# A change to a kernel

A Trainium2 kernel in raw Bass. Each change is traced through the code before it is run; then its result is given, and at the end why.

## The inputs

From the reference program:

~~~python
D_MODEL = 1024
BATCH = 1
SEQ = 512
DEPTH = 2
DEC_BATCH = 8
DEC_SEQ = 4
PAST_LEN = 256
PAGE_SIZE = 128
N_EVEN = (DEPTH + 1) // 2
N_ODD = DEPTH // 2
RET_HEADS = 4
RET_DK = 128
RET_DV = 128
RET_CHUNK = 128
RET_THETA = 10000.0
SG_GROUPS = 4
SG_CH = 128
SG_CHUNK = 128
RET_W = RET_HEADS * RET_DK
SG_W = SG_GROUPS * SG_CH
EVEN_IN = 4 * RET_W + 2 * SG_W
EVEN_OUT = RET_HEADS * RET_DV + SG_W
NSA_HEADS = 16
NSA_KV = 4
HEAD_DIM = D_MODEL // NSA_HEADS
NSA_REP = NSA_HEADS // NSA_KV
NSA_Q_W = NSA_HEADS * HEAD_DIM
NSA_KV_W = 6 * NSA_KV * HEAD_DIM
ODD_IN = NSA_Q_W + NSA_KV_W + 3 * NSA_HEADS
CMP_LEN = 32
CMP_STRIDE = 16
SEL_BLK = 64
SEL_TOPK = 16
SEL_QBLK = 64
WINDOW = 512
WIN_BLK = 128
ROPE_DIM = HEAD_DIM // 4
ROPE_THETA = 500000.0
ATTN_SCALE = HEAD_DIM ** -0.5
D_FF = ((8 * D_MODEL // 3 + 127) // 128) * 128
CONV_W = 3
EPS = 1e-6
NEG = -1e30
FORCE = 1e9
kernel_name = 'retnet_gmlp_nsa_convffn_hybrid_step'
~~~

The reference program's inputs, by name, type and shape:

~~~text
x_prompt: float32 [1, 512, 1024]
x_sample: float32 [8, 4, 1024]
state_ret: float32 [1, 8, 4, 128, 128]
cache_cmp: float32 [1, 20, 128, 2, 4, 64]
cache_sel: float32 [1, 20, 128, 2, 4, 64]
state_win: float32 [1, 8, 256, 2, 4, 64]
state_ffn: float32 [2, 8, 2, 5632]
page_table: int32 [8, 2]
norm_mix_pre: float32 [2, 1024]
norm_mix_post: float32 [2, 1024]
norm_ffn_pre: float32 [2, 1024]
norm_ffn_post: float32 [2, 1024]
e_w_in: float32 [1, 1024, 3072]
e_w_out: float32 [1, 1024, 1024]
e_sg_ln_g: float32 [1, 512]
e_sg_ln_b: float32 [1, 512]
e_sg_w: float32 [1, 4, 128, 128]
e_sg_b: float32 [1, 4, 128]
o_w_in: float32 [1, 1024, 2608]
o_w_out: float32 [1, 1024, 1024]
o_pe_k: float32 [1, 32, 64]
o_pe_v: float32 [1, 32, 64]
o_phi_k: float32 [1, 32, 64, 64]
o_phi_v: float32 [1, 32, 64, 64]
f_w_in: float32 [2, 1024, 5632]
f_conv_w: float32 [2, 3, 5632]
f_conv_b: float32 [2, 5632]
f_w_out: float32 [2, 2816, 1024]
~~~

## The kernel

This version passes the check below. Parts that the changes do not touch are left out, as marked.

~~~python
from contextlib import ExitStack
import numpy as np
import concourse.bass as bass
from concourse import mybir
F32 = mybir.dt.float32
F32R = mybir.dt.float32r
ALU = mybir.AluOpType
ACT = mybir.ActivationFunctionType
AX_X = mybir.AxisListType.X
P = 128
D = 1024
DC = D // P
SEQ, DB, DS = 512, 8, 4
NS = DB * DS
# ... lines 15 to 17 left out
NT = 1 + SEQ // P
# ... lines 19 to 21 left out
G, R, HD = 4, 4, 64
# ... lines 23 to 26 left out
NCP = (SEQ - 32) // 16 + 1
# ... lines 28 to 34 left out
UNIT = 2048
# ... lines 36 to 38 left out
def tile_start(t):
    return 0 if t == 0 else NS + P * (t - 1)
def shape_constants():
# ... lines 42 to 90 left out
    for j in range(2):
        pj[:, j] = ((i // 64) == j)[:, None]
    c["pair_of"] = pj.reshape(P, -1)
# ... lines 94 to 102 stand in the diff
            for i in range(FH):
                units.append(("ffn_in", layer, (half, i), 2))
# ... lines 105 to 111 stand in the diff
UNITS = unit_plan()
FIRST_CHUNK = [sum(u[3] for u in UNITS[:n]) for n in range(len(UNITS) + 1)]
# ... lines 114 to 121 stand in the diff
    def __call__(self, ins, sem=None):
        sem = self.chain if sem is None else sem
        self.count[id(sem)] = self.count.get(id(sem), 0) + 1
        ins.then_inc(sem, 1)
        self.last = (sem, self.count[id(sem)])
    def wait(self):
        self.eng.wait_ge(*self.last)
def build_program(nc, a, o):
    with ExitStack() as ctx:
# ... lines 131 to 149 left out
        raw = sb("raw", [P, 2, UNIT])
        wH, wL = sb("wH", [P, 2, UNIT], F32R), sb("wL", [P, 2, UNIT], F32R)
# ... lines 152 to 180 left out
        vN, svn = sb("vN", [P, NT, 512]), sb("svn", [P, NT, 512])
# ... lines 182 to 202 left out
        xsE = sb("xsE", [P, DC, NS], at=st_at)
# ... lines 204 to 219 left out
        qN = sb("qN", [P, NT, D])
        KV_AT = place["at"]
        kvN, gN = sb("kvN", [P, NT, 3 * 512]), sb("gN", [P, NT, 48])
        cosO, sinO, rt = sb("cosO", [P, NT, 8]), sb("sinO", [P, NT, 8]), sb("rt", [P, 4, NT * 32])
        kcP, vcP, vcPt = sb("kcP", [P, 2, NCP]), sb("vcP", [NCP, 2, P]), sb("vcPt", [P, 2, NCP])
# ... lines 225 to 234 left out
        xsO = sb("xsO", [P, DC, NS], at=R0 + 87808)
# ... lines 236 to 256 left out
        gemm = [ctx.enter_context(nc.psum_tensor(f"gemm{n}", [P, 2, 512], F32)) for n in range(2)]
        misc = ctx.enter_context(nc.psum_tensor("misc", [P, 4, 512], F32))
        b4, b5, b6, b7 = (misc[:, n, :] for n in range(4))
        scratch = nc.dram_tensor("gate_scratch", (NS, 16, 3), F32).ap()
        POOLED = (1, 3, 5)
        def chunk_added(eng, post, m):
            if m in POOLED:
# ... lines 264 to 275 stand in the diff
            return ap.rearrange("p (a b) -> p a b", a=4)
        raw_ready = [sem("raw_ready0"), sem("raw_ready1")]
        hi_ready, lo_ready = sem("hi_ready"), sem("lo_ready")
        gemm_done = sem("gemm_done")
        evacuated = [sem("evacuated0"), sem("evacuated1")]
        phase = sem("phase")
        h_hi, h_ready, ht_ready = sem("h_hi"), sem("h_ready"), sem("ht_ready")
# ... lines 283 to 285 left out
        pe_c, act_c, dve_c, pool_c = sem("pe_chain"), sem("act_chain"), sem("dve_chain"), sem("pool_chain")
        loads, x_in = sem("first_loads"), sem("x_in")
        ident_in = sem("ident_in")
# ... lines 289 to 294 stand in the diff
        cmp_done, cmp_ev, vct_turned = sem("cmp_done"), sem("cmp_ev"), sem("vct_turned")
        e_in = sem("e_in")
        gate_turned, gate_ready, gates_s, gates_sev = sem("gate_turned"), sem("gate_ready"), sem("gates_s"), sem("gates_sev")
# ... lines 298 to 312 left out
        o_in, trig_in, o_ropes = sem("o_in"), sem("trig_in"), sem("o_ropes")
        cp_turned, cp_ev, cp_done, cp_set, vp_turned = (sem("cp_turned"), sem("cp_ev"), sem("cp_done"), sem("cp_set"),
                                                               sem("vp_turned"))
# ... lines 316 to 339 left out
        def meet(eng, order, n):
            order(eng.drain(), phase)
            if eng is nc.gpsimd:
                eng.wait_ge(phase, N_BAR * (n + 1))
        PAGES_AT = {3: (0,), 4: (1,), 5: (2,), 6: (3, 4), 7: (5, 6)}
# ... lines 345 to 352 stand in the diff
            src = gemm[1][half, :, :].rearrange("p a (b j g r n) -> p (a b) j g r n", b=4, j=2, g=2, n=DS)
            def dst(h):
                return h[half, 4 * j:4 * j + 4, 0:NS].rearrange("p r (b n) -> p r b n", b=DB)
            return dst, src[:, :, j, g2, 0:R, :].rearrange("p b r n -> p r b n")
# ... lines 357 to 369 left out
        def unit_source(u):
            kind, layer, n, _ = UNITS[u]
            s = u % 2
            if kind == "odd_out":
                w = a["o_w_out"][0].rearrange("(j g r d) n -> j g d r n", j=2, g=2, r=R)
                for j in range(2):
# ... lines 376 to 381 stand in the diff
            elif kind == "odd_in":
                width = 48 if n == 10 else 256
                yield (raw[:, s, :].rearrange("p (k n) -> p k n", k=DC)[:, :, 0:width],
                       a["o_w_in"][0][:, 256 * n:256 * n + width].rearrange("(k p) n -> p k n", p=P))
        def unit_view(t, u):
            kind, _, n, _ = UNITS[u]
# ... lines 388 to 408 left out
        def _(sp):
            sp.dma_start(ident[:, :], a["ident"]).then_inc(ident_in, 16)
            sp.dma_start(xin[0:NS, 0, :], a["x_sample"].rearrange("b s d -> (b s) d")).then_inc(x_in, 16)
            for n in range(2):
                sp.dma_start(xin[:, 1 + 2 * n:3 + 2 * n, :], a["x_prompt"][0][256 * n:256 * n + 256, :].rearrange("(t p) d -> p t d", p=P)).then_inc(x_in, 16)
# ... lines 414 to 421 stand in the diff
                for half in range(2):
                    u0 = (F0 if layer == 0 else F1) + half * (FH + DC)
# ... lines 424 to 429 left out
                    if layer or half:
                        sp.wait_ge(lo_ready, u0 - 1)
                        load_in(u0 % 2, 0)
                    with sp.Fori(0, FH // 2) as t:
                        for z in range(2):
                            sp.wait_ge(lo_ready, t * 2 + (u0 + z))
                            load_in((u0 + z + 1) % 2, t * 2 + (z + 1))
                    u1 = u0 + FH
                    with sp.Fori(0, DC // 2) as t:
                        for z in range(2):
                            slot = (u1 + z) % 2
                            sp.wait_ge(lo_ready, t * 2 + (u1 + z - 1))
                            sp.dma_start(raw[:, slot, 0:FH * P].rearrange("p (k n) -> p k n", k=FH),
                                         w_out[:, :, t * 2 + z, :]).then_inc(raw_ready[slot], 16)
            sp.wait_ge(x_in, 48)
            for u in range(F0):
                if u == E_OUT + 3:
                    sp.wait_ge(phase, 2 * N_BAR)
                    for n in range(1, 4, 2):
                        load_page(sp, n, page_sp[n // 2 % 2])
                    for z, phi in enumerate((phiK, phiV)):
                        src = a[("o_phi_k", "o_phi_v")[z]][0].rearrange("(t l) d e -> l d t e", l=2)
                        for l in range(2):
                            sp.dma_start(phi[64 * l:64 * l + 64, :, :], src[l]).then_inc(phi_in, 16)
                load_unit(u)
            sp.wait_ge(lo_ready, F0 - 1)
# ... lines 456 to 463 left out
            for sem_ in qk_ev:
                sp.wait_ge(sem_, 6)
            for b in range(2):
                load_rows(sp, b, row_first[b])
            sp.wait_ge(lo_ready, O_OUT + 1)
            load_rows(sp, 2, row_first[2])
            sp.wait_ge(ks_turned, 2)
            load_rows(sp, 4, row_first[0])
            sp.wait_ge(os_done, 2)
            load_rows(sp, 6, row_first[1])
            sp.wait_ge(os_done, 3)
# ... lines 475 to 477 left out
            for m0, m1 in ((0, 4), (4, 7), (7, 8)):
                sp.wait_ge(out_ev, 2 * m1)
                cols = slice(m0 * P, m1 * P)
                sp.dma_start(o["y_prompt"][0].rearrange("(t p) d -> p t d", p=P)[:, :, cols], yout[:, 1:NT, cols]).then_inc(out_stored, 16)
                sp.dma_start(o["y_sample"].rearrange("b s d -> (b s) d")[:, cols], yout[0:NS, 0, cols]).then_inc(out_stored, 16)
            sp.wait_ge(out_stored, 96)
        @block.tensor
        def _(pe):
            order = Order(pe, pe_c)
            def turn(out, in_, sem_=None, k=P, base=0):
                ins = pe.transpose(out, in_, ident[base:base + k, base:base + k])
                if sem_ is not None:
                    order(ins, sem_)
                return ins
# ... lines 492 to 497 stand in the diff
                if part_of[0] == 0:
                    take_slot(c)
                for n_k, k in list(enumerate(ks or range(nk)))[part_of[0]:part_of[1]]:
                    if fill is not None:
                        pe.wait_ge(h_ready, DC * fill + n_k + 1)
# ... lines 503 to 505 left out
                    wh, wl = wH[:, u % 2, at:at + m], wL[:, u % 2, at:at + m]
                    for part, (w, x) in enumerate(((wh, xh), (wh, xl), (wl, xh))):
                        for n in range(2):
                            ins = pe.matmul(gemm[c % 2][0:m, n, 0:TH], w, x[:, k, n * TH:(n + 1) * TH],
# ... lines 510 to 547 stand in the diff
                take_slot(c + 1)
                for k in range(DC):
                    pe.wait_ge(h_ready, DC * fill + k + 1)
                    for j in range(2):
                        at = k * 256 + j * P
                        wh, wl = wH[:, u % 2, at:at + P], wL[:, u % 2, at:at + P]
# ... lines 554 to 585 left out
            pe.wait_ge(ident_in, 16)
# ... lines 587 to 591 left out
            for dc in range(DC):
                if dc >= 2:
                    pe.wait_ge(xt_ready, dc - 1)
# ... lines 595 to 678 left out
                                    wmT[0:4, g, 0:4].unsqueeze(1).to_broadcast([4, DB, 4]), start=True, stop=True)
                order(ins, gates_s)
# ... lines 681 to 694 stand in the diff
                        if n >= 8 and j == 0:
                            if n == 8:
                                pe.wait_ge(mix_ready, NT)
# ... lines 698 to 707 left out
            last = FIRST_CHUNK[E_OUT] - 1
            pe.wait_ge(evacuated[last % 2], last // 2 + 1)
# ... lines 710 to 740 left out
            def compress(z, l0, l1):
# ... lines 742 to 745 left out
                if z and l0 == 0:
                    last = FIRST_CHUNK[F0] - 1
                    pe.wait_ge(evacuated[1], last // 2 + 1)
# ... lines 749 to 788 left out
            def ffn_product(weight_slot, chunk, j, nk, xh, xl):
                width, (count, odd) = P if nk == FH else 256, chunk
                pe.wait_ge(evacuated[odd], count)
                for k in range(nk):
                    at = k * width + (j * P if width == 256 else 0)
                    wh, wl = wH[:, weight_slot, at:at + P], wL[:, weight_slot, at:at + P]
# ... lines 795 to 798 left out
                ins.then_inc(gemm_done, 1)
            def ffn(layer, fill, n):
                first = F0 if layer == 0 else F1
                for half in range(2):
                    u0, e0 = first + half * (FH + DC), (2 * layer + half) * FH
                    c0 = FIRST_CHUNK[u0]
# ... lines 805 to 819 left out
                    with pe.Fori(0, FH // 2) as t:
                        for z in range(2):
# ... lines 822 to 829 left out
                            turn(b7[0:64, 0:P], tail[:, (e0 + i - 1) % 2, :]).then_inc(tail_turned, 1)
# ... lines 831 to 862 left out
            ffn(0, 2, 3)
            next_norm(4, sqf)
# ... lines 865 to 870 stand in the diff
                for z in range(4):
                    for t in range(4):
                        turn(misc[:, z, t * P:(t + 1) * P], kvN[:, t + 1, z * P:(z + 1) * P], cp_turned if t == 3 else None)
            def compress_prompt(z):
                pe.wait_ge(o_in, ODD_LOADS)
                pe.wait_ge(cp_ev, 4)
                for l in range(CL // 2):
                    for g2 in range(2):
                        ins = pe.matmul(b7[64 * g2:64 * g2 + 64, z * 2 * NCP:(z + 1) * 2 * NCP], (phiK2, phiV2)[z][:, l, :],
                                        cPT[:, z, l % 8, g2, :, l // 8:l // 8 + NCP], start=(l == 0), stop=(l == CL // 2 - 1))
                order(ins, cp_done)
# ... lines 882 to 901 stand in the diff
                    compress_prompt((n - 5) // 2)
# ... lines 903 to 909 stand in the diff
                turn(b4[:, z * NS:(z + 1) * NS], qN[0:NS, 0, z * P:(z + 1) * P], qs_turned if z == 7 else None, k=NS)
            meet(pe, order, 3)
# ... lines 912 to 959 left out
            def turn_in(n):
                j, z = TURNS[n]
                bank = 2 + n % 2 if n < 6 else 3
# ... lines 963 to 1094 left out
        def _(act):
            order = Order(act, act_c)
            def activate(out, in_, func, sem_=None, **kw):
                order(act.activation(out, in_, func, **kw), sem_)
            def split_hi(u):
# ... lines 1100 to 1106 stand in the diff
                if DC * n + m >= 2:
                    act.wait_ge(sq_used, DC * n + m - 1)
                activate(sq[m % 2], src, ACT.Square, sq_ready)
# ... lines 1110 to 1114 left out
            def fill_hi(fill, k, src, first=0):
                if k == first and fill:
                    act.wait_ge(gemm_done, FIRST_CHUNK[FILL_AFTER[fill]])
# ... lines 1118 to 1122 left out
            def chunk_ready(c):
                act.wait_ge(gemm_done, c + 1)
                return gemm[c % 2]
# ... lines 1126 to 1129 left out
            act.wait_ge(gain_ready, 1)
            for dc in range(DC):
                act.wait_ge(xt_ready, dc + 1)
                square(0, dc, xT[:, dc, :], sqx)
            root(0)
            split_hi(0)
            norm_fill(0, 0)
            meet(act, order, 0)
# ... lines 1138 to 1158 stand in the diff
                        activate(halves(silu_g[:, 2 * (what - 6) + j, :]), chunk_ready(c)[:, :, 0:TH], ACT.Silu, evacuated[c % 2])
            load_root()
            c = FIRST_CHUNK[E_IN + 9] + 1
            act.wait_ge(evacuated[c % 2], c // 2 + 1)
# ... lines 1163 to 1189 left out
            def take_blocks(z):
                ps = gemm[1][:, 0, :] if z else b7
# ... lines 1192 to 1202 left out
            def project_out(first, n):
                for i in range(4):
# ... lines 1205 to 1207 left out
                    for j in range(2):
# ... lines 1209 to 1213 left out
                        act.wait_ge(evacuated[c % 2], c // 2 + 1)
# ... lines 1215 to 1225 left out
            def ffn(layer, n):
# ... lines 1227 to 1230 left out
                for half in range(2):
                    for i in range(FH):
                        u, e = first + half * (FH + DC) + i, (2 * layer + half) * FH + i
                        U = up[e % 2]
                        for j in range(2):
                            c = FIRST_CHUNK[u] + j
                            ps = chunk_ready(c)
# ... lines 1238 to 1248 left out
                            act.wait_ge(evacuated[c % 2], c // 2 + 1)
# ... lines 1250 to 1261 left out
                        if i == 0:
                            act.wait_ge(gemm_done, FIRST_CHUNK[first + half * (FH + DC)])
                        activate(aH[:, i, :], gated[:, :], ACT.Copy, act_hi)
                    for m in range(DC):
# ... lines 1266 to 1270 left out
                        else:
                            act.wait_ge(evacuated[c % 2], c // 2 + 1)
# ... lines 1273 to 1291 left out
            def take_rows_turned(z):
                act.wait_ge(cp_turned, z + 1)
                for g2 in range(2):
                    tokens = misc[64 * g2:64 * g2 + 64, z, :].rearrange("p (u s l) -> p l s u", s=8, l=2)
                    for l in range(2):
                        activate(cPT[64 * l:64 * l + 64, z // 2, :, g2, z % 2, :], tokens[:, l, :, :], ACT.Copy, cp_ev if g2 and l else None)
            for n in range(11):
# ... lines 1299 to 1324 stand in the diff
                    activate((kcP, vcPt)[z][:, :, :], b7[:, z * 2 * NCP:(z + 1) * 2 * NCP].rearrange("p (j m) -> p j m", j=2),
# ... lines 1326 to 1332 stand in the diff
                _, qt, w, _, _ = attention_unit(n)
                if w == 0:
                    act.wait_ge(c_sub, n // 9 + 1)
                    part = pr[:, n % 4, :, 0:R * NCP]
# ... lines 1337 to 1339 left out
                for g2 in range(2):
                    act.wait_ge(masked, masks_done(n) + g2 - 1)
                    part = pr[:, n % 4, g2, 0:keys]
# ... lines 1343 to 1360 left out
            act.wait_ge(gemm_done, FIRST_CHUNK[O_OUT])
# ... lines 1362 to 1409 left out
            for z in range(4):
                dst, src = sample_heads(z)
# ... lines 1412 to 1427 left out
        def _(dve):
# ... lines 1429 to 1440 left out
            def fill_lo(fill, k, src, first=0):
                dve.wait_ge(h_hi, DC * fill + (k - first) % DC + 1)
# ... lines 1443 to 1457 left out
            def residual(n):
# ... lines 1459 to 1466 left out
                order.wait()
                dve.wait_ge(x_pooled, POOLED_AFTER + len(POOLED) * (n // 2 + 1))
            dve.wait_ge(xt_turned, 1)
            order(dve.tensor_copy(xT[:, :, 0:NS], misc[:, 2, 0:DC * NS].rearrange("p (c t) -> p c t", c=DC)), gain_ready)
            for dc in range(DC):
                dve.wait_ge(xt_turned, dc + 2)
                order(dve.tensor_copy(xT[:, dc, NS:T], misc[:, 1 + 2 * (dc % 2), :]), xt_ready)
            dve.wait_ge(xt_turned, DC + 2)
# ... lines 1475 to 1481 stand in the diff
                order(dve.tensor_tensor(wmT[:, :, :], by4(b7), tril[:, :].unsqueeze(1).to_broadcast([P, 4, P]), ALU.mult), gate_ready)
                dve.wait_ge(gates_s, 1)
                order(dve.tensor_tensor(wmS[:, :, :], b5[0:NS, 0:4 * NS].rearrange("p (g i) -> p g i", g=4),
                                        same_s[:, :].unsqueeze(1).to_broadcast([NS, 4, NS]), ALU.mult), gates_sev)
            def layer_norm():
                dve.wait_ge(e_in, E_LOADS)
                allx = svn[:, :, :].rearrange("p t (g c) -> p (t g) c", g=4)
                def per_group(row):
                    return lns[:, row, :].unsqueeze(2).to_broadcast([P, 4 * NT, P])
                order.wait()
# ... lines 1492 to 1505 stand in the diff
                          ln_var if t == NT - 1 else None)
            def layer_norm_scaled():
                allx = svn[:, :, :].rearrange("p t (g c) -> p (t g) c", g=4)
# ... lines 1509 to 1512 left out
                order.wait()
                order(dve.tensor_tensor(allx, allx, per_group(3), ALU.mult))
                for op, vec in ((ALU.mult, lng), (ALU.add, lnb)):
                    order.wait()
                    order(dve.tensor_tensor(svn[:, :, :], svn[:, :, :], vec[:, :].unsqueeze(1).to_broadcast([P, NT, 512]), op),
                          svn_ready if vec is lnb else None)
            def rope(c, what, j):
                rc = 2 * what + j
                dst, h = (qT, rc) if what < 2 else (kT, rc - 4)
# ... lines 1522 to 1526 left out
                order.wait()
# ... lines 1528 to 1561 left out
            def sample_states(h):
                dve.wait_ge(s0_done, h + 1)
                for bb, bank in enumerate((b4, b5)):
                    part = s0[:, 4 * bb:4 * bb + 4, h % 2, :]
                    order(dve.scalar_tensor_tensor(part, part, float(GAMMA[h] ** DS), by4(bank), ALU.mult, ALU.add),
                          s0_ready if bb else None)
            def mix_tokens():
                for c in range(NT):
                    dve.wait_ge(mixed, c + 1)
                    w = NS if c == 0 else P
                    ps = misc[:, c % 2, 0:4 * w].rearrange("p (g i) -> p g i", g=4)
                    if c:
                        order(dve.tensor_tensor(uT[:, :, tile_start(c):tile_start(c) + P], ps, sgb[:, :, :], ALU.add), mix_ready)
                    else:
                        for g in range(4):
# ... lines 1577 to 1606 stand in the diff
                        order(dve.tensor_tensor(halves(uT[:, m, :]), halves(uT[:, m, :]), gemm[c % 2][:, :, 0:TH], ALU.mult), evacuated[c % 2])
                    if n >= 8 and j == 0:
# ... lines 1609 to 1625 left out
            last = FIRST_CHUNK[E_OUT] - 1
            dve.wait_ge(evacuated[last % 2], last // 2 + 1)
# ... lines 1628 to 1660 left out
            def ffn(layer):
                first = F0 if layer == 0 else F1
                for half in range(2):
                    for i in range(FH):
                        u, e = first + half * (FH + DC) + i, (2 * layer + half) * FH + i
                        U = up[e % 2]
                        for j in range(2):
# ... lines 1668 to 1670 left out
                            order.wait()
# ... lines 1672 to 1684 left out
                    for m in range(DC):
                        u = first + half * (FH + DC) + FH + m
                        split_lo(u + 1)
                        if half:
                            c = FIRST_CHUNK[u]
                            dve.wait_ge(gemm_done, c + 1)
                            order(dve.tensor_tensor(halves(y[:, m, :]), halves(y[:, m, :]), gemm[c % 2][:, :, 0:TH], ALU.add), evacuated[c % 2])
            project_out(E_OUT)
            residual(1)
            norm_fill(2, 2)
# ... lines 1695 to 1701 stand in the diff
                u = O_IN + n
# ... lines 1703 to 1727 stand in the diff
                    sin = sinO[:, :, :].unsqueeze(2).to_broadcast([P, NT, 4, 8])
                    for dst, p1, p2 in ((ta, x1, cos), (tb, x2, sin), (tc, x2, cos), (td, x1, sin)):
                        order(dve.tensor_tensor(dst, p1, p2, ALU.mult))
                    order.wait()
                    order(dve.tensor_tensor(x1, ta, tb, ALU.subtract))
                    order(dve.tensor_tensor(x2, tc, td, ALU.add), o_ropes)
                    order.wait()
# ... lines 1735 to 1738 left out
            order.wait()
# ... lines 1740 to 1745 left out
            def mask(n):
# ... lines 1747 to 1750 left out
                if w == 0:
                    part = pr[:, n % 4, :, 0:R * NCP].rearrange("p g (r m) -> p g r m", r=R)
                    order(dve.tensor_tensor(part, gemm[n % 2][:, :, 0:R * NCP].rearrange("p g (r m) -> p g r m", r=R),
                                            cmask[:, qt, :].unsqueeze(1).unsqueeze(1).to_broadcast([P, 2, R, NCP]), ALU.add), masked)
                    order.wait()
                    order(dve.tensor_reduce(cmx[:, :, :], part, AX_X, ALU.max))
                    order.wait()
# ... lines 1758 to 1763 left out
            def normalise(n):
# ... lines 1765 to 1772 left out
                order.wait()
                order(dve.reciprocal(crs[:, 1, :, :], crs[:, 0, :, :]))
                order.wait()
# ... lines 1776 to 1798 left out
            dve.wait_ge(gemm_done, FIRST_CHUNK[O_OUT])
# ... lines 1800 to 1818 left out
            order.wait()
# ... lines 1820 to 1822 left out
            order.wait()
            order(dve.reciprocal(rsc[:, :, 2], rss[:, :, 2]))
            order.wait()
            dve.wait_ge(gs_in, GS_LOADS)
            order(dve.tensor_tensor(rsc[:, :, 2], rsc[:, :, 2], gS[:, :, 0], ALU.mult))
            order.wait()
            order(dve.tensor_tensor(css[:, :, :], css[:, :, :], rsc[:, :, 2].unsqueeze(2).to_broadcast([P, DB, NCS]), ALU.mult))
            order.wait()
# ... lines 1831 to 1836 left out
            for b in range(DB):
# ... lines 1838 to 1847 left out
                for br in range(2):
# ... lines 1849 to 1851 left out
                    order.wait()
                    order(dve.tensor_scalar(prs[:, b % 2, br, :], prs[:, b % 2, br, :], rsc[:, b, br:br + 1], gS[:, b, br + 1:br + 2], ALU.mult, ALU.mult), s_scaled)
            take_outputs(DB - 1)
            for z in range(4):
                dve.wait_ge(o_hi, 8 + 4)
                dst, src = sample_heads(z)
# ... lines 1858 to 1866 left out
        def _(pool):
# ... lines 1868 to 1870 left out
            order.wait()
            order(pool.memset(mean_k[:, :, :].rearrange("p h m -> p (h m)")[:, 0:33 * (RH - 1) + 1:33], 1.0 / DK), consts)
            order(pool.memset(eps[:, :], EPS), consts)
            for dst, src in ((spread[:, :, :], a["spread"].rearrange("p (q m) -> p q m", q=4)),
                             (gin[0:2, :], a["norm_mix_pre"]), (gin[2:4, :], a["norm_mix_post"]),
                             (gin[4:6, :], a["norm_ffn_pre"]), (gin[6:8, :], a["norm_ffn_post"])):
                pool.dma_start(dst, src).then_inc(loads, 16)
# ... lines 1878 to 1974 left out
            def store_rows(br, sem_):
                name = ("cmp_rows", "sel_rows", "win")[br]
                last = FIRST_CHUNK[O_IN + 2 * br + 2] - 1
# ... lines 1978 to 1980 left out
                dst = o[f"{name}_prompt"][0, 0].rearrange("(t p) z g d -> p t (z g d)", p=P)
                pool.dma_start(dst, kvN[:, 1:NT, 512 * br:512 * br + 512]).then_inc(sem_, 16)
                if br < 2:
                    dst = o[f"{name}_sample"][0].rearrange("b s z g d -> (b s) (z g d)")
# ... lines 1985 to 2010 left out
            for n in range(N_UNITS):
                j, qt, w, r, br = attention_unit(n)
                if w == 0:
                    part = pr[:, n % 4, :, 0:R * NCP].rearrange("p g (r m) -> p g r m", r=R)
                    pool.wait_ge(c_factor, n // 9 + 1)
                    order(pool.tensor_tensor(part, part, crs[:, 2, :, :].unsqueeze(3).to_broadcast([P, 2, R, NCP]), ALU.mult), scaled)
                else:
                    pool.wait_ge(recip_ready, 8 * (n // 9) + w)
                    keys = (qt + 1) * P
                    for g2 in range(2):
                        at = (br + 1) * 16 + (2 * j + g2) * R + r
                        part = pr[:, n % 4, g2, 0:keys]
# ... lines 2023 to 2075 left out
~~~

## The check

Each version is built for the chip and then run in the instruction-level simulator with its race detector on. The run must end, and the outputs must be finite and agree with the reference within bounds. A version can fail by a data race, a semaphore race, a deadlock, NaN or inf, wrong values, a read of memory that it has not written, or a refusal by the build. The simulator fills memory that was never written with NaN and refuses most reads of bytes that still belong to an earlier tile.

## Change 1, to the kernel above

~~~diff
--- before.py
+++ after.py
@@ -94,9 +94,11 @@
     return {k: np.ascontiguousarray(v, dtype=np.float32) for k, v in c.items()}
 CONSTANTS = shape_constants()
 def unit_plan():
-    units = []
-    for n in (10, 11, 4, 5, 0, 1, 2, 3, 8, 9, 6, 7):
-        units.append(("even_in", 0, n, 5 if n in (4, 5, 10, 11) else 2))
+    def by_tokens(kind, columns):
+        return [(kind, 0, (columns, part), 4 * part) for part in range(2)]
+    units = by_tokens("even_tok", 2560) + by_tokens("even_tok", 1024)
+    for n in (0, 1, 2, 3, 8, 9, 6, 7):
+        units.append(("even_in", 0, n, 2))
     units += [("even_out", 0, n, 2) for n in range(4)]
     def ffn(layer):
         for half in range(2):
@@ -105,7 +107,11 @@
             for m in range(DC):
                 units.append(("ffn_out", layer, (half, m), 1))
     ffn(0)
-    units.extend(("odd_in", 0, n, 1 if n == 10 else 5) for n in (4, 5, 6, 7, 8, 9, 10, 0, 1, 2, 3))
+    for columns in (1024, 1536, 2048):
+        units += by_tokens("odd_tok", columns)
+    units.append(("odd_in", 0, 10, 1))
+    for columns in (0, 512):
+        units += by_tokens("odd_tok", columns)
     units.extend(("odd_out", 0, n, 2) for n in range(4))
     ffn(1)
     return units
@@ -114,8 +120,13 @@
 E_IN, E_OUT, F0 = 0, 12, 16
 FFN_UNITS = 2 * (FH + DC)
 O_IN = F0 + FFN_UNITS
-O_OUT = O_IN + 11
+O_OUT, O_GATES = O_IN + 11, O_IN + 6
 F1 = O_OUT + 4
+TOKEN_UNITS = [u for u in range(len(UNITS)) if UNITS[u][0] in ("even_tok", "odd_tok")]
+def token_part(u):
+    return UNITS[u][2][1]
+def parts_before(u):
+    return TOKEN_UNITS.index(u)
 class Order:
     def __init__(self, eng, chain):
         self.eng, self.chain, self.count, self.last = eng, chain, {}, None
@@ -264,12 +275,8 @@
                 eng.wait_ge(x_pooled, POOLED_AFTER + len(POOLED) * post + POOLED.index(m) + 1)
             else:
                 eng.wait_ge(x_ready, (DC - len(POOLED)) * post + m + 1 - sum(k < m for k in POOLED))
-        def first_bank(c, t):
-            return b7 if t == NT - 1 else gemm[(c + t) % 2][:, t // 2, :]
-        def tile_of(u, j):
-            if u in (E_IN, O_IN):
-                return j
-            return (1, 0, 2, 3, 4)[j]
+        def token_bank(u, t):
+            return gemm[(FIRST_CHUNK[u] + t - 1) % 2][:, (t - 1) // 2, :]
         def halves(ap):
             return ap.rearrange("p (a b) -> p a b", a=2)
         def by4(ap):
@@ -289,6 +296,10 @@
         consts = sem("consts_set")
         x_pooled, POOLED_AFTER = consts, 3
         xt_turned, xt_ready, gain_ready = sem("xt_turned"), sem("xt_ready"), sem("gain_ready")
+        part_done, PARTS_AFTER = ident_in, 16
+        sample_read, READS_AFTER = xt_turned, DC + 2
+        xs_ready, XS_AFTER = gain_ready, 2
+        sample_ev, SAMPLES_AFTER = xt_ready, DC
         phi_in, page_in = sem("phi_in"), [sem(f"page_in{n}") for n in range(2)]
         page_turned, page_ev, pe_in_land = sem("page_turned"), sem("page_ev"), sem("pe_in_land")
         pe_clear, paired, pe_turned, pe_ev, bias_ev = sem("pe_clear"), sem("paired"), sem("pe_turned"), sem("pe_ev"), sem("bias_ev")
@@ -345,8 +356,8 @@
         PAIRED_AT = ((), (0, 1), (2, 3, 4), (5, 6, 7))
         FILL_AFTER = [0, E_OUT, F0, O_IN, F1]
         NORM_GAIN = [0, 2, 4, 6, 1, 3, 5, 7]
-        def heads_of(t, g):
-            return qN[:, t, (g // 2) * 512:(g // 2) * 512 + 512].rearrange("p (r g d) -> p r g d", r=R, g=2)[:, :, g % 2, :]
+        def queries_of(t, j):
+            return qN[:, t, j * 512:j * 512 + 512].rearrange("p (r g d) -> p g r d", r=R, g=2)
         def sample_heads(z):
             j, g2 = z // 2, z % 2
             half = slice(64 * g2, 64 * g2 + 64)
@@ -376,6 +387,11 @@
                     for g2 in range(2):
                         yield (raw[64 * g2:64 * g2 + 64, s, 1024 * j:1024 * j + 1024].rearrange("p (r n) -> p r n", r=R),
                                w[j, g2, :, :, 256 * n:256 * n + 256])
+            elif kind in ("even_tok", "odd_tok"):
+                columns, part = n
+                w = {"even_tok": a["e_w_in"], "odd_tok": a["o_w_in"]}[kind][0]
+                yield (raw[:, s, :].rearrange("p (k n) -> p k n", k=DC // 2),
+                       w[512 * part:512 * part + 512, columns:columns + 512].rearrange("(k p) n -> p k n", p=P))
             elif kind in ("even_in", "even_out"):
                 w = {"even_in": a["e_w_in"], "even_out": a["e_w_out"]}[kind][0]
                 yield raw[:, s, :].rearrange("p (k n) -> p k n", k=DC), w[:, 256 * n:256 * n + 256].rearrange("(k p) n -> p k n", p=P)
@@ -414,8 +430,8 @@
             def load_unit(u):
                 if u >= 2:
                     sp.wait_ge(lo_ready, u - 1)
-                    if UNITS[u - 2][3] == NT and u - 2 not in (E_IN, O_IN):
-                        sp.wait_ge(gemm_done, FIRST_CHUNK[u - 2] + 2)
+                    if u - 2 in TOKEN_UNITS:
+                        sp.wait_ge(sample_read, READS_AFTER + parts_before(u - 2) + 1)
                 for dst, src in unit_source(u):
                     sp.dma_start(dst, src).then_inc(raw_ready[u % 2], 16)
             def load_ffn(layer):
@@ -492,6 +508,10 @@
             def take_slot(c):
                 if c >= 2:
                     pe.wait_ge(evacuated[c % 2], c // 2)
+            def take_bank(c, shared):
+                count = c // 2 - (1 if shared else 0)
+                if count > 0:
+                    pe.wait_ge(evacuated[c % 2], count)
             def feature_chunk(u, j, nk, xh, xl, fill=None, ks=None, m=P, act_from=None, part_of=(0, None)):
                 c = FIRST_CHUNK[u] + j
                 width = P if nk == FH else 256
@@ -510,38 +530,53 @@
                                             start=(n_k == 0 and part == 0), stop=(n_k == nk - 1 and part == 2))
                 if part_of[1] is None:
                     order(ins, gemm_done)
-            def token_products(u, k, t, bank, width=256):
-                ts = tile_start(t)
-                wh, wl = wH[:, u % 2, k * 256:k * 256 + width], wL[:, u % 2, k * 256:k * 256 + width]
+            def token_products(u, k, t):
+                ts, at = tile_start(t), (k % 4) * 512
+                wh, wl = wH[:, u % 2, at:at + 512], wL[:, u % 2, at:at + 512]
                 xh, xl = hH[:, k, ts:ts + P], hL[:, k, ts:ts + P]
                 for part, (x, w) in enumerate(((xh, wh), (xh, wl), (xl, wh))):
-                    ins = pe.matmul(bank[:, 0:width], x, w, start=(k == 0 and part == 0), stop=(k == DC - 1 and part == 2))
+                    ins = pe.matmul(token_bank(u, t), x, w, start=(k == 0 and part == 0), stop=(k == DC - 1 and part == 2))
                 return ins
-            def token_chunk(u, j):
-                c = FIRST_CHUNK[u] + j
-                take_slot(c)
-                for k in range(DC):
-                    ins = token_products(u, k, tile_of(u, j), first_bank(c, 0))
-                order(ins, gemm_done)
-            def sample_chunk(u, j, xs):
-                c = FIRST_CHUNK[u] + j
-                take_slot(c)
-                for k0 in range(0, DC, 4):
-                    for q in range(4):
-                        k = k0 + q
-                        ins = pe.matmul(gemm[c % 2][32 * q:32 * q + 32, 0, 0:256], xs[:, k, :], raw[:, u % 2, k * 256:(k + 1) * 256],
-                                        start=(k0 == 0), stop=(k0 == 4))
-                order(ins, gemm_done)
-            def first_tiles(u, fill):
-                c = FIRST_CHUNK[u]
-                take_slot(c)
-                take_slot(c + 1)
-                for k in range(DC):
-                    pe.wait_ge(h_ready, DC * fill + k + 1)
-                    for t in range(NT):
-                        ins = token_products(u, k, t, first_bank(c, t))
-                        if k == DC - 1:
-                            order(ins, gemm_done)
+            def sample_products(u, xs):
+                part = token_part(u)
+                if part == 0 and u != E_IN:
+                    pe.wait_ge(sample_ev, SAMPLES_AFTER + parts_before(u) // 2)
+                if u in (E_IN, O_IN):
+                    pe.wait_ge(xs_ready, XS_AFTER + (1 if u == E_IN else 2))
+                for q in range(4):
+                    ins = pe.matmul(b4[32 * q:32 * q + 32, :], xs[:, 4 * part + q, :], raw[:, u % 2, q * 512:(q + 1) * 512],
+                                    start=(part == 0), stop=(part == 1))
+                order(ins, sample_read)
+            def token_unit(u, xs, fill=None):
+                part, c0 = token_part(u), FIRST_CHUNK[u]
+                ks = range(4 * part, 4 * part + 4)
+                after_tokens = u - 1 in TOKEN_UNITS
+                if part:
+                    sample_products(u, xs)
+                elif fill is None:
+                    sample_products(u, xs)
+                if part == 0:
+                    for t in range(1, 3):
+                        take_bank(c0 + t - 1, after_tokens)
+                if fill is not None:
+                    for t in range(3, 5):
+                        take_bank(c0 + t - 1, True)
+                    for k in ks:
+                        pe.wait_ge(h_ready, DC * fill + k + 1)
+                        for t in range(1, NT):
+                            ins = token_products(u, k, t)
+                    order(ins, part_done)
+                    sample_products(u, xs)
+                    return
+                for t in range(1, NT):
+                    if part == 0 and t >= 3:
+                        take_bank(c0 + t - 1, True)
+                    for k in ks:
+                        ins = token_products(u, k, t)
+                    if part:
+                        order(ins, gemm_done)
+                if part == 0:
+                    order(ins, part_done)
             def first_pair(u, fill):
                 c = FIRST_CHUNK[u]
                 take_slot(c)
@@ -681,14 +716,8 @@
             for n in range(12):
                 u = E_IN + n
                 unit(u)
-                if n == 0:
-                    first_tiles(u, 0)
-                elif UNITS[u][3] == 5:
-                    for j in range(NT):
-                        if tile_of(u, j):
-                            token_chunk(u, j)
-                        else:
-                            sample_chunk(u, j, xsE)
+                if n < 4:
+                    token_unit(u, xsE, 0 if n == 0 else None)
                 else:
                     for j in range(2):
                         feature_chunk(u, j, DC, hH, hL)
@@ -865,6 +894,7 @@
             meet(pe, order, 2)
             def turn_rows():
                 pe.wait_ge(o_ropes, 1)
+                pe.wait_ge(sample_ev, SAMPLES_AFTER + 4)
                 last = FIRST_CHUNK[O_IN + 2] - 1
                 for c in (last - 1, last):
                     pe.wait_ge(evacuated[c % 2], c // 2 + 1)
@@ -882,20 +912,16 @@
             for n in range(11):
                 u = O_IN + n
                 unit(u)
-                if UNITS[u][2] == 10:
+                if u == O_GATES:
                     feature_chunk(u, 0, DC, hH, hL, m=48)
                     c = FIRST_CHUNK[u]
                     pe.wait_ge(evacuated[c % 2], c // 2 + 1)
                     for t in range(NT):
                         turn(b5[:, 48 * t:48 * t + 48], gT[:, tile_start(t):tile_start(t) + P], g_turned if t == NT - 1 else None, k=48)
-                elif n == 0:
-                    first_tiles(u, 3)
                 else:
-                    for j in range(NT):
-                        if tile_of(u, j):
-                            token_chunk(u, j)
-                        else:
-                            sample_chunk(u, j, xsO)
+                    if n == 4:
+                        pe.wait_ge(cp_ev, 1)
+                    token_unit(u, xsO, 3 if n == 0 else None)
                 if n == 3:
                     turn_rows()
                 elif n in (5, 7):
@@ -903,7 +929,7 @@
                 elif n == 8:
                     pe.wait_ge(cp_set, 2)
                     for j in range(2):
-                        turn(b4[0:NCP, j * P:(j + 1) * P], vcPt[:, j, :], vp_turned if j else None)
+                        turn(b6[0:NCP, j * P:(j + 1) * P], vcPt[:, j, :], vp_turned if j else None)
             stay_busy(8)
             pe.wait_ge(o_ropes, 7)
             for z in range(8):
@@ -1100,7 +1126,9 @@
                 if u >= LAST_UNIT:
                     return
                 act.wait_ge(raw_ready[u % 2], landed[u])
-                if u >= 2:
+                if u - 2 in TOKEN_UNITS and token_part(u - 2) == 0:
+                    act.wait_ge(part_done, PARTS_AFTER + parts_before(u - 2) // 2 + 1)
+                elif u >= 2:
                     act.wait_ge(gemm_done, FIRST_CHUNK[u - 1])
                 activate(unit_view(wH, u), unit_view(raw, u), ACT.Copy, hi_ready)
             def square(n, m, src, sq):
@@ -1138,21 +1166,22 @@
             for n in range(12):
                 u = E_IN + n
                 split_hi(u + 1)
-                what = UNITS[u][2]
+                if n in (0, 1, 2):
+                    continue
+                what = UNITS[u][2] if n > 3 else None
                 for j in range(UNITS[u][3]):
                     c = FIRST_CHUNK[u] + j
-                    if what < 4:
+                    if n > 3 and what < 4:
                         rc = 2 * what + j
                         ps = chunk_ready(c)
                         if rc:
                             act.wait_ge(roped, rc)
                         activate(halves(swp[0:64, :]), ps[64:128, :, 0:TH], ACT.Copy)
                         activate(halves(swp[64:128, :]), ps[0:64, :, 0:TH], ACT.Copy, swapped)
-                    elif what < 6:
-                        if tile_of(u, j) == 0:
-                            continue
-                        activate(vN[:, tile_of(u, j), 256 * (what % 2):256 * (what % 2) + 256], chunk_ready(c)[:, 0, 0:256], ACT.Copy, evacuated[c % 2])
-                        if n == 3 and j == 2:
+                    elif n == 3:
+                        chunk_ready(c)
+                        activate(vN[:, j + 1, :], token_bank(u, j + 1), ACT.Copy, evacuated[c % 2])
+                        if j == 1:
                             act.wait_ge(ln_var, 1)
                             activate(lns[:, 2, :], lns[:, 1, :], ACT.Sqrt, ln_root, bias=eps[:, 0:1], scale=1.0 / P)
                     elif what in (6, 7):
@@ -1299,26 +1328,22 @@
                 u = O_IN + n
                 if n < 10:
                     split_hi(u + 1)
-                what = UNITS[u][2]
-                if what == 10:
+                if u == O_GATES:
                     c = FIRST_CHUNK[u]
                     activate(halves(gT[:, :]), chunk_ready(c)[0:48, :, 0:TH], ACT.Sigmoid, evacuated[c % 2])
                     act.wait_ge(g_turned, 1)
                     activate(gN[:, :, :], b5[:, 0:48 * NT].rearrange("p (t e) -> p t e", t=NT), ACT.Copy, g_ready)
                     continue
-                for j in range(NT):
-                    t = tile_of(u, j)
-                    if n and t == 0:
-                        continue
-                    c = FIRST_CHUNK[u] + j
+                for j in range(UNITS[u][3]):
+                    t, c, columns = j + 1, FIRST_CHUNK[u] + j, UNITS[u][2][0]
                     chunk_ready(c)
-                    ps = first_bank(FIRST_CHUNK[u], j) if n == 0 else gemm[c % 2][:, 0, :]
-                    if what < 4:
-                        activate(heads_of(t, what), ps[:, 0:256].rearrange("p (r d) -> p r d", r=R), ACT.Copy, evacuated[c % 2])
-                    elif what < 10:
-                        activate(kvN[:, t, (what - 4) * 256:(what - 3) * 256], ps[:, 0:256], ACT.Copy, evacuated[c % 2])
-                    if n == 4:
-                        take_rows_turned(t - 1)
+                    if columns < D:
+                        activate(queries_of(t, columns // 512), token_bank(u, t).rearrange("p (g r d) -> p g r d", g=2, r=R), ACT.Copy, evacuated[c % 2])
+                    else:
+                        activate(kvN[:, t, columns - D:columns - D + 512], token_bank(u, t), ACT.Copy, evacuated[c % 2])
+                if n == 4:
+                    for t in range(4):
+                        take_rows_turned(t)
                 if n in (5, 7):
                     z = (n - 5) // 2
                     act.wait_ge(cp_done, z + 1)
@@ -1326,7 +1351,7 @@
                              ACT.Identity, cp_set, bias=pe_bias[:, z:z + 1])
                 elif n == 8:
                     act.wait_ge(vp_turned, 1)
-                    activate(vcP[:, :, :], b4[0:NCP, 0:2 * P].rearrange("p (j e) -> p j e", j=2), ACT.Copy)
+                    activate(vcP[:, :, :], b6[0:NCP, 0:2 * P].rearrange("p (j e) -> p j e", j=2), ACT.Copy)
             split_hi(O_OUT)
             meet(act, order, 3)
             def exps(n):
@@ -1475,7 +1500,7 @@
             order(dve.tensor_copy(gains[:, :, :], gemm[1][:, 0, 0:DC * 8].rearrange("p (c t) -> p c t", c=DC)), gain_ready)
             order.wait()
             norm_fill(0, 0)
-            order(dve.tensor_copy(xsE[:, :, :], y[:, :, 0:NS]))
+            order(dve.tensor_copy(xsE[:, :, :], y[:, :, 0:NS]), xs_ready)
             meet(dve, order, 0)
             def gate_weights():
                 dve.wait_ge(gate_turned, 1)
@@ -1492,14 +1517,11 @@
                 order(dve.tensor_reduce(lns[:, 3, :], allx, AX_X, ALU.add))
                 order.wait()
                 order(dve.tensor_scalar(lns[:, 0, :], lns[:, 3, :], -1.0 / P, None, ALU.mult))
-                sample_rows(E_IN + 2, vN[0:NS, 0, 0:256])
                 order.wait()
                 order(dve.tensor_tensor(allx, allx, per_group(0), ALU.add))
                 split_lo(E_IN + 3)
                 for t in range(NT):
                     order.wait()
-                    if t == NT - 1:
-                        sample_rows(E_IN + 3, vN[0:NS, 0, 256:512])
                     order(dve.tensor_tensor(lnt[:, :], svn[:, t, :], svn[:, t, :], ALU.mult))
                     order.wait()
                     order(dve.tensor_reduce(lns[:, 1, 4 * t:4 * t + 4], by4(lnt[:, :]), AX_X, ALU.add),
@@ -1577,30 +1599,33 @@
                             order(dve.tensor_tensor(uT[:, g, 0:NS].rearrange("p (b i) -> p b i", b=DB), ps[:, g, :].rearrange("p (b i) -> p b i", b=DB),
                                                     sgb[:, g, 0:DS].unsqueeze(1).to_broadcast([P, DB, DS]), ALU.add), mix_ready if g == 3 else None)
             def sample_rows(u, dst, view=lambda ps: ps):
-                c = FIRST_CHUNK[u] + 1
-                ps = [view(gemm[c % 2][32 * q:32 * q + 32, 0, 0:256]) for q in range(4)]
-                dve.wait_ge(gemm_done, c + 1)
+                ps = [view(b4[32 * q:32 * q + 32, :]) for q in range(4)]
+                dve.wait_ge(sample_read, READS_AFTER + parts_before(u) + 1)
                 order(dve.tensor_copy(dst, ps[0]))
                 for q in range(1, 4):
                     order.wait()
-                    order(dve.tensor_tensor(dst, dst, ps[q], ALU.add), evacuated[c % 2] if q == 3 else None)
+                    order(dve.tensor_tensor(dst, dst, ps[q], ALU.add), sample_ev if q == 3 else None)
             for n in range(12):
                 u = E_IN + n
                 if n != 2:
                     split_lo(u + 1)
-                what = UNITS[u][2]
+                if n == 0:
+                    order(dve.memset(svn[:, 0, :], 0.0))
+                    order.wait()
+                elif n == 1:
+                    sample_rows(u, svn[0:NS, 0, :])
+                elif n == 3:
+                    sample_rows(u, vN[0:NS, 0, :])
+                what = UNITS[u][2] if n > 3 else None
                 for j in range(UNITS[u][3]):
                     c = FIRST_CHUNK[u] + j
-                    if what < 4:
+                    if n == 1:
+                        dve.wait_ge(gemm_done, c + 1)
+                        order(dve.tensor_copy(svn[:, j + 1, :], token_bank(u, j + 1)), evacuated[c % 2])
+                    elif n < 4:
+                        continue
+                    elif what < 4:
                         rope(c, what, j)
-                    elif what >= 10 and tile_of(u, j) == 0 and n:
-                        order(dve.memset(svn[:, 0, 256 * (what % 2):256 * (what % 2) + 256], 0.0))
-                        order.wait()
-                        sample_rows(u, svn[0:NS, 0, 256 * (what % 2):256 * (what % 2) + 256])
-                    elif what >= 10:
-                        dve.wait_ge(gemm_done, c + 1)
-                        ps = first_bank(FIRST_CHUNK[u], j) if n == 0 else gemm[c % 2][:, 0, :]
-                        order(dve.tensor_copy(svn[:, tile_of(u, j), 256 * (what % 2):256 * (what % 2) + 256], ps[:, 0:256]), evacuated[c % 2])
                     elif what in (8, 9):
                         m = 2 * (what - 8) + j
                         dve.wait_ge(gemm_done, c + 1)
@@ -1695,7 +1720,7 @@
             ffn(0)
             residual(3)
             norm_fill(4, 3)
-            order(dve.tensor_copy(xsO[:, :, :], y[:, :, 0:NS]))
+            order(dve.tensor_copy(xsO[:, :, :], y[:, :, 0:NS]), xs_ready)
             order.wait()
             meet(dve, order, 2)
             for n in range(11):
@@ -1703,25 +1728,26 @@
                 if n < 10:
                     split_lo(u + 1)
                 if n == 0:
-                    order(dve.memset(kvN[:, 0, 256:3 * 512], 0.0))
+                    order(dve.memset(kvN[:, 0, :], 0.0))
                 elif n == 1:
                     order(dve.memset(qN[:, 0, :], 0.0))
                     order.wait()
-                what = UNITS[u][2]
-                if n and what < 4:
-                    sample_rows(u, heads_of(0, what)[0:NS], lambda ps: ps.rearrange("p (r d) -> p r d", r=R))
-                elif n and what < 10:
-                    sample_rows(u, kvN[0:NS, 0, (what - 4) * 256:(what - 3) * 256])
-                if what in (4, 6, 8, 0, 1, 2, 3):
-                    if n:
-                        order.wait()
-                    for last in (FIRST_CHUNK[u + 1] - 2, FIRST_CHUNK[u + 1] - 1):
-                        dve.wait_ge(evacuated[last % 2], last // 2 + 1)
+                if u not in TOKEN_UNITS or token_part(u) == 0:
+                    continue
+                columns = UNITS[u][2][0]
+                if columns < D:
+                    sample_rows(u, queries_of(0, columns // 512)[0:NS], lambda ps: ps.rearrange("p (g r d) -> p g r d", g=2, r=R))
+                else:
+                    sample_rows(u, kvN[0:NS, 0, columns - D:columns - D + 512])
+                order.wait()
+                for last in (FIRST_CHUNK[u + 1] - 2, FIRST_CHUNK[u + 1] - 1):
+                    dve.wait_ge(evacuated[last % 2], last // 2 + 1)
+                for g in ((0, 1) if columns < D else (0,)):
                     dve.wait_ge(trig_in, 32)
-                    if what < 4:
-                        x = qN[:, :, (what // 2) * 512:(what // 2) * 512 + 512].rearrange("p t (r g d) -> p t r g d", r=R, g=2)[:, :, :, what % 2, :]
+                    if columns < D:
+                        x = qN[:, :, columns:columns + 512].rearrange("p t (r g d) -> p t r g d", r=R, g=2)[:, :, :, g, :]
                     else:
-                        x = kvN[:, :, (what - 4) * 256:(what - 3) * 256].rearrange("p t (g d) -> p t g d", g=G)
+                        x = kvN[:, :, columns - D:columns - D + 256].rearrange("p t (g d) -> p t g d", g=G)
                     x1, x2 = x[:, :, :, 0:8], x[:, :, :, 8:16]
                     ta, tb, tc, td = (rt[:, z, :].rearrange("p (t h d) -> p t h d", t=NT, h=4) for z in range(4))
                     cos = cosO[:, :, :].unsqueeze(2).to_broadcast([P, NT, 4, 8])
~~~

### Trace

1. Hunks in order.
- `unit_plan`: 512-column half-depth token units `(columns, part)`, with 0 or 4 chunks.
- Constants: `O_GATES`, `TOKEN_UNITS`, `parts_before`.
- `token_bank`: four `gemm` banks; `b7` is no longer used for tokens.
- Semaphore aliases: `part_done`=`ident_in`, `sample_read`=`xt_turned`, `xs_ready`=`gain_ready`, `sample_ev`=`xt_ready`.
- `queries_of`, `unit_source` and `load_unit`: layouts and one SP wait.
- PE: `take_bank`, `token_products`, `sample_products` (into `b4`), `token_unit`, `turn_rows`, and `vcPt` turned into `b6`.
- ACT: `split_hi` wait and evacuation loops.
- DVE: `xs_ready` increments, memsets, `sample_rows`, ropes.

2. Chunk numbers. E_IN+0..4 start at 0, 0, 4, 4, 8. E_OUT starts at 8+16=24 and F0 at 32. With FH=11 the FFN holds 2*(22+8)=60 chunks, so O_IN starts at 92. Its units start at 92, 92, 96, 96, 100, 100, gates 104, then 105, 105, 109, 109; O_OUT starts at 113. The old starts were 36 for E_OUT and 155 for O_OUT, so parities match (24 even, 113 odd).

3. Does `take_bank` guard the right bank? At c0=4, t=1 gives c=4 and count 2-1=1: `evacuated[0]>=1`, chunk 0, the last user of `gemm[0]` bank 0. t=3 gives c=6 and count 2: chunk 2, bank 1. At c0=105 after the gates: t=1 needs 52 odd evacuations (through 103); t=2 needs 53 even ones, the gate chunk 104 included; t=3 needs 107//2-1=52, through 103, the last user of `gemm[1]` bank 1; t=4 needs 53, through 104. At c0=109: t=1 needs 53, through 105, and t=4 (c=112) needs 55, through 108. Each count covers the previous occupant. For O_IN, t=3 needs 47-1=46, every even chunk before 92.

4. Accumulation. Each tile has its own bank, started at k=0 and stopped at k=7 across two units. The Trainium skill's PSUM page says that a first matmul clears a whole bank on its quadrants; nothing else starts a group in these banks between the parts. For samples, four 32-partition quadrants of `b4` start at part 0 and continue at part 1. A 512-column fp32 output is exactly one bank.

5. Aliased counts. `xt_turned` reaches DC+2=10 before the products (DVE waits for `DC + 2`), so unit E_IN's read gives 11, as SP expects. `gain_ready` is 2 before, then 3 for `xsE` and 4 for `xsO`, matching `XS_AFTER + 1` and `+ 2`. `xt_ready` is 8; sample evacuations are 9 (E_IN+1), 10 (E_IN+3), 11, 12 and so on. `ident_in` is 16 from one DMA; PE passes `pe.wait_ge(ident_in, 16)` before its first part increment, so 17 cannot help meet that wait. `Order` on PE would count `part_done` from 1, too low, but PE's printed code never calls `order.wait()`.

6. Slot reuse. `split_hi(2)` waits for 17, the end of E_IN's token products. `split_hi(3)` waits for `gemm_done>=FIRST_CHUNK[2]=4`, the end of E_IN+1. For O_OUT, u-2=O_IN+9 is a part 0, index 12, so 16+7=23, the seventh part. `raw` is also read by sample matmuls: SP's `sample_read` wait covers it. The removed SP `gemm_done` wait protected the old sample chunk, which this replaces.

7. Is `b4` safe across pairs? E_IN+2 waits for `sample_ev>=9`, the DVE read of E_IN+1. `turn_rows` overwrites all four `misc` banks after `SAMPLES_AFTER + 4`=12, which is O_IN+3's read. Then n=4 writes `b4` after `cp_ev,1`, ACT's last read of bank z=0. The later `b4` transposes follow `o_ropes,7`, which DVE reaches after the last `sample_rows`.

8. `b6` for `vcPt`: its earlier reader is `take_rows_turned(2)`; PE passed `cp_ev,4` in `compress_prompt`. ACT reads `b6` at n=8 after `vp_turned`; PE's next unit n=10 needs ACT's later `split_hi(O_IN+10)`, issued after that read on a FIFO engine.

9. Do evacuations mix engines? DVE evacuates chunks 0..3, ACT 4..7. ACT cannot reach chunk 4 until `gemm_done>=5`, and PE has waited for all four DVE evacuations by then. No count can be met by the wrong increment.

10. Deadlock in E. ACT at n=3, j=1 waits for `ln_var`. DVE's `layer_norm` needs only svn chunks 0..3 and `split_lo(E_IN+3)`, whose hi part ACT did at n=2. PE's chunk 8 then waits for ACT. No cycle.

11. Deadlock in O. PE at n=3 needs `sample_ev` 12; DVE first does `split_lo(O_IN+4)`, fed by ACT's n=3 `split_hi`, which needs the part of O_IN+2. PE at n=4 needs `cp_ev`; ACT's preceding `split_hi(O_IN+5)` needs `gemm_done>=100`, already produced at n=3. Open all along.

12. Values. Columns 2560=256*10 and 1024=256*4 match units 10/11 and 4/5. Query columns go (g r d) into (r g d), as `heads_of` placed them. K ropes take 256 columns at offsets 0, 512, 1024. `o_ropes` totals 3+2*2=7, as awaited.

13. Never-written rows: tile 0 of `svn`, `kvN` and `qN` is now zeroed in full before `sample_rows`; previously a full tile product filled the first 256 columns. `vN` rows 32..127 of tile 0 were unwritten before as well (ACT skipped that tile).

14. Readers of sample rows once followed `evacuated`. `store_rows` prints `FIRST_CHUNK[O_IN + 2 * br + 2] - 1`: 95, 99, 103, still right; its waits are left out. A wait on the unit's rope would cover the sample rows, since DVE does these first. In E, PE waits for chunk 23's evacuation; the odd count 12 includes DVE's chunk 19, after the samples.

15. Places not visible: the bank of `stay_busy(8)`, any `misc` use in the omitted lines of the E loop, `unit_view` for the new kinds, and lines 1735 to 1738, which DVE's new `continue` might skip. No printed line shows a fault there.

16. Weighing: bank counts, semaphore offsets, slot reuse and column layouts agree on every trip traced. The riskiest access is the sample accumulation in `b4` beside `turn_rows`; `pe.wait_ge(sample_ev, SAMPLES_AFTER + 4)` and `pe.wait_ge(cp_ev, 1)` close it. The forecast is a pass, with a hidden `misc` user as the remaining risk of a data race.

Verdict before the run: it passes the check (chance of passing: 75 in 100).

### Result

The version passed the check. It also gave the right result on a Trainium2 chip.

## Why change 1 passed

A near version failed with a data race:

~~~text
RaceCondition: Single-core race (core 0)
READ(kvN_127) without proper synchronization with prior op WRITE(kvN_127) which is DVE instruction #467, but this READ is only synchronized with DVE instructions through #466.
Prior Instruction I-12185 : DVE TensorTensor wait:S[dve_chain]>=129 out=[dt.float32@kvN_127_set:[[7680, 32], [1, 512]]] in=[dt.float32@kvN_127_set:[[7680, 32], [1, 512]], dt.float32@misc_set+196608:[[2048, 32], [1, 512]]] op=AluOpType.add  update:S[ident_in]++1
[cut]
~~~

From that version to this one:

~~~diff
--- before.py
+++ after.py
@@ -297,8 +297,8 @@
         x_pooled, POOLED_AFTER = consts, 3
         xt_turned, xt_ready, gain_ready = sem("xt_turned"), sem("xt_ready"), sem("gain_ready")
-        part_done, PARTS_AFTER = xt_ready, DC
+        part_done, PARTS_AFTER = ident_in, 16
         sample_read, READS_AFTER = xt_turned, DC + 2
         xs_ready, XS_AFTER = gain_ready, 2
-        sample_ev, SAMPLES_AFTER = ident_in, 16
+        sample_ev, SAMPLES_AFTER = xt_ready, DC
         phi_in, page_in = sem("phi_in"), [sem(f"page_in{n}") for n in range(2)]
         page_turned, page_ev, pe_in_land = sem("page_turned"), sem("page_ev"), sem("pe_in_land")
~~~

The place that could most easily have broken is the bare `order.wait()` between `sample_rows` and the rope on DVE. `Order` waits for its own count: `self.count[id(sem)] = ... + 1`, then `self.eng.wait_ge(*self.last)`. The rule, from the code: this guards an instruction only if that `Order` made all earlier increments of the semaphore.

Here `sample_ev, SAMPLES_AFTER = xt_ready, DC` keeps it right. DVE made all 8 earlier `xt_ready` increments through the same `order`, so after O_IN+1 the count and the semaphore are both 11.

In the near version `sample_ev` was `ident_in`, already 16 from a DMA. DVE's count would be 3, so its wait passes at once. The message fits: the prior operation is the q=3 add (`misc_set+196608`, 96 rows of 2048) with `update:S[ident_in]++1`, and the read is ordered only through #466. The reader is cut off; likely it is the rope's multiply of `kvN`. The Trainium skill's VectorE page says that DRAIN does not make a same-engine read-after-write safe.

`part_done` may sit on `ident_in`, because PE's printed code has no `order.wait()`; left-out lines are not visible. Other pairings: not run.

The trace in hindsight. Step 5 came nearest. It saw that `Order` on PE would count `part_done` "from 1, too low", but did not test DVE's `order.wait()` after `sample_rows`, where that hazard decides the near version; step 16 named `b4` instead.

Step 8, "PE's next unit n=10", is false: it is n=9, whose printed token code does not touch `b6`. Step 10, "needs only svn chunks 0..3 and split_lo(E_IN+3)", is false: `layer_norm` also has `dve.wait_ge(e_in, E_LOADS)`. Step 13, "previously a full tile product filled the first 256 columns", is false for `qN`: `dve.memset(qN[:, 0, :], 0.0)` is an unchanged line, so its tile 0 was zeroed in full before too. None of these changes the result.

Steps 14 and 15 rest on left-out lines. For the simulator, the pass settles the doubts about hidden `misc` users and lines 1735 to 1738.

To carry over. When a change reuses a semaphore under a second name, check each helper that waits for its own count: all earlier increments of that semaphore must have gone through that same helper, or its wait passes early.
